# A change to a kernel

A Trainium2 kernel in Tile. Each change is traced through the code before it is run; then its result is given, and at the end why.

## The inputs

From the reference program:

~~~python
D_MODEL = 1024
BATCH = 1
SEQ = 1024
DEPTH = 1
DEC_BATCH = 8
DEC_SEQ = 1
PAST_LEN = 8192
PAGE_SIZE = 128
CONF_CH = D_MODEL // 2
CONF_KW = 31
N_HEADS = 4
HEAD_K = 128
HEAD_V = 128
QK_DIM = N_HEADS * HEAD_K
V_DIM = N_HEADS * HEAD_V
QKV_DIM = 2 * QK_DIM + V_DIM
SHORT_KW = 4
CHUNK = 64
D_FF = -(-(8 * D_MODEL) // (3 * 256)) * 256
RMS_EPS = 1e-6
LN_EPS = 1e-5
O_GLU_A = CONF_CH
O_GLU_B = 2 * CONF_CH
O_QKV = O_GLU_B + QKV_DIM
O_Z = O_QKV + V_DIM
O_BETA = O_Z + N_HEADS
O_ALPHA = O_BETA + N_HEADS
O_MERGE_A = O_ALPHA + D_MODEL
IN_DIM = O_MERGE_A + D_MODEL
kernel_name = "hybrid_conformer_gdn_adaln_step"
_first_inputs = setup_inputs
_narrow_inputs = setup_inputs
~~~

The reference program's inputs, by name, type and shape:

~~~text
x_prompt: float32 [1, 1024, 1024]
x_sample: float32 [8, 1, 1024]
c_prompt: float32 [1, 1024]
c_sample: float32 [8, 1024]
state_conformer_conv: float32 [1, 8, 30, 512]
state_short_conv: float32 [1, 8, 3, 1536]
state_delta: float32 [1, 8, 4, 128, 128]
w_ada: float32 [1, 1024, 6144]
b_ada: float32 [1, 6144]
norm1_g: float32 [1, 1024]
w_in: float32 [1, 1024, 5128]
conf_dw_w: float32 [1, 31, 512]
conf_dw_b: float32 [1, 512]
conf_ln_g: float32 [1, 512]
conf_ln_b: float32 [1, 512]
w_conf_out: float32 [1, 512, 1024]
short_conv_w: float32 [1, 4, 1536]
a_log: float32 [1, 4]
dt_bias: float32 [1, 4]
delta_norm_g: float32 [1, 128]
w_delta_out: float32 [1, 512, 1024]
w_merge_out: float32 [1, 1024, 1024]
norm2_g: float32 [1, 1024]
w_ffn_in: float32 [1, 1024, 5632]
w_ffn_out: float32 [1, 2816, 1024]
final_norm_g: float32 [1024]
~~~

## The kernel

This version passes the check below.

~~~python
from contextlib import ExitStack
import numpy as np
import concourse.bass as bass
import concourse.tile as tile
from concourse import mybir
from concourse._compat import with_exitstack
from concourse.masks import make_identity
F32 = mybir.dt.float32
F32R = mybir.dt.float32r
AF = mybir.ActivationFunctionType
ALU = mybir.AluOpType
AX = mybir.AxisListType
PSUM = bass.MemoryType.PSUM
DRAM = bass.MemoryType.DRAM
P = 128
NP = 1024
NS = 8
T = NP + NS
NCH = T // 3
KD = 8
NH = 4
NCK = 8
KW = 31
SW = 4
NF = 22
RMS_EPS = 1e-6
LN_EPS = 1e-5
FGROUPS = (6, 6, 5, 5)
NHALF = 8
_PAR = [("g1", 8), ("g2", 8), ("gf", 8), ("bada", 48), ("cdw", 4 * KW), ("cdb", 4),
        ("clg", 4), ("clb", 4), ("scw", 12 * SW), ("dng", 1), ("alog", 4), ("dtb", 4)]
POFF = {}
_o = 0
for _n, _w in _PAR:
    POFF[_n] = (_o, _w)
    _o += _w
NPAR = _o
GLU_A, GLU_B, QT0, KT0, VT0, ZT0, MA0, MB0 = 0, 4, 8, 12, 16, 20, 24, 32
@with_exitstack
def trunk_step(ctx, tc, I, O):
    nc = tc.nc
    V, A, G, PE, SP = nc.vector, nc.scalar, nc.gpsimd, nc.tensor, nc.sync
    cst = ctx.enter_context(tc.tile_pool(name="cst", bufs=1))
    hp = ctx.enter_context(tc.tile_pool(name="hp", bufs=16))
    dp = ctx.enter_context(tc.tile_pool(name="dp", bufs=14))
    fp = ctx.enter_context(tc.tile_pool(name="fp", bufs=6))
    up_ = ctx.enter_context(tc.tile_pool(name="up", bufs=2))
    wp = ctx.enter_context(tc.tile_pool(name="wp", bufs=2))
    tp = ctx.enter_context(tc.tile_pool(name="tp", bufs=NHALF))
    cp = ctx.enter_context(tc.tile_pool(name="cp", bufs=3))
    sm = ctx.enter_context(tc.tile_pool(name="sm", bufs=2))
    pp = ctx.enter_context(tc.tile_pool(name="pp", bufs=8, space=PSUM))
    dr = ctx.enter_context(tc.tile_pool(name="dr", bufs=1, space=DRAM))
    def slot_h(name, dt=F32):
        return hp.tile([P, T], dt, tag="h", name=name)
    def slot(name, dt=F32):
        return dp.tile([P, T], dt, tag="d", name=name)
    def slot_f(name, dt=F32):
        return fp.tile([P, T], dt, tag="f", name=name)
    def slot_u(name, dt=F32):
        return up_.tile([P, NP + 30], dt, tag="u", name=name)
    def bank(name):
        return pp.tile([P, 512], F32, tag="ps", name=name)
    def half(name):
        return tp.tile([P, 512], F32, tag="t", name=name)
    def chunk(name):
        return cp.tile([P, NCH], F32, tag="c", name=name)
    ident = cst.tile([P, P], F32, name="ident")
    make_identity(nc, ident)
    ones = cst.tile([P, 32], F32, name="ones")
    V.memset(ones, 1.0)
    sel = cst.tile([P, P], F32, name="sel")
    V.memset(sel, 0.0)
    for g in range(4):
        V.memset(sel[32 * g:32 * g + 1, :], 1.0)
    eps6 = cst.tile([P, 1], F32, name="eps6")
    V.memset(eps6, RMS_EPS)
    eps5 = cst.tile([P, 1], F32, name="eps5")
    V.memset(eps5, LN_EPS)
    par = cst.tile([P, NPAR], F32, name="par")
    cT = cst.tile([P, KD, 32], F32, name="cT")
    SP.dma_start(cT, I["cT"])
    A.activation(cT, cT, AF.Silu)
    def pr(name, i, n=1):
        o = POFF[name][0]
        return par[:, o + i:o + i + n]
    mods = cst.tile([P, 6, KD, 9], F32, name="mods")
    SH1, SC1, GT1, SH2, SC2, GT2 = range(6)
    def split(dst_hi, dst_lo, src):
        A.activation(dst_hi, src, AF.Copy)
        G.tensor_tensor(dst_lo, src, dst_hi.bitcast(F32), ALU.subtract)
    def vsplit(dst_hi, dst_lo, src):
        A.activation(dst_hi, src, AF.Copy)
        V.tensor_tensor(dst_lo, src, dst_hi.bitcast(F32), ALU.subtract)
    def weights(src, n):
        raw = wp.tile([P, 1024], F32, tag="raw", name="raw", bufs=1)
        SP.dma_start(raw[:, :n], src)
        hi = wp.tile([P, 1024], F32R, tag="hi", name="whi")
        lo = wp.tile([P, 1024], F32R, tag="lo", name="wlo")
        split(hi[:, :n], lo[:, :n], raw[:, :n])
        return hi, lo
    def passes(w, xs, k, off):
        hi, lo = w
        s = slice(off + k * P, off + k * P + P)
        return ((hi[:, s], xs[k][0]), (hi[:, s], xs[k][1]), (lo[:, s], xs[k][0]))
    def product(w, xs, nk, n, off=0, name="mm"):
        ps = bank(name)
        i, last = 0, 3 * nk - 1
        for k in range(nk):
            for l, r in passes(w, xs, k, off):
                PE.matmul(ps[:, :NCH], l, r[:, n * NCH:(n + 1) * NCH], start=i == 0, stop=i == last)
                i += 1
        return ps
    def rows_sum(srcs, c0, c1):
        w4 = (c1 - c0) // 4
        ps = bank("rs")
        for i, s in enumerate(srcs):
            for g in range(4):
                PE.matmul(ps[32 * g:32 * g + 32, :w4], ones, s[:, c0 + g * w4:c0 + (g + 1) * w4],
                          start=i == 0, stop=i == len(srcs) - 1)
        return ps, w4
    def rows_bcast(dst, rows, c0, w4):
        for g in range(4):
            ps = bank("rb")
            PE.matmul(ps[:, :w4], sel[32 * g:32 * g + 32, :], rows[32 * g:32 * g + 32, :w4],
                      start=True, stop=True)
            A.activation(dst[:, c0 + g * w4:c0 + (g + 1) * w4], ps[:, :w4], AF.Copy)
    def rstd(dst, srcs, c0, c1, n, eps):
        ps, w4 = rows_sum(srcs, c0, c1)
        r = half("rr")
        A.activation(r[:, :w4], ps[:, :w4], AF.Sqrt, scale=1.0 / n, bias=eps)
        V.reciprocal(r[:, :w4], r[:, :w4])
        rows_bcast(dst, r, c0, w4)
    def ada_out(ps, n, dsts):
        rw = half("adr")
        A.activation(rw[:, :n], ps[:, :n], AF.Copy)
        for j in range(n // P):
            pt = bank("adt")
            PE.transpose(pt[:, :P], rw[:, j * P:(j + 1) * P], ident)
            for g in range(4):
                mod, kt = dsts[g][j]
                V.tensor_scalar(mods[:, mod, kt, :], pt[:, 32 * g:32 * g + 9],
                                pr("bada", mod * KD + kt), None, ALU.add)
    def ada_round(srcs, n, dsts, pool_tile):
        ps = bank("ada")
        per = 1024 // (4 * n)
        for d in range(KD // per):
            raw = pool_tile()
            SP.dma_start(raw[:, :1024], srcs[d])
            for kk in range(per):
                k = d * per + kk
                for g in range(4):
                    c = kk * 4 * n + g * n
                    PE.matmul(ps[32 * g:32 * g + 32, :n], cT[:, k, :], raw[:, c:c + n],
                              start=k == 0, stop=k == KD - 1)
        ada_out(ps, n, dsts)
    x = [slot(f"x{k}") for k in range(KD)]
    for k in range(KD):
        SP.dma_start(x[k], I["x"][:, k, :])
    SP.dma_start(par, I["par"])
    sq = []
    for k in range(KD):
        s = slot_f("sq")
        A.activation(s, x[k], AF.Square)
        sq.append(s)
    rb = slot("rb1")
    rstd(rb, sq, 0, T, 1024.0, eps6)
    a1 = cst.tile([P, KD, 9], F32, name="a1")
    hs = [(slot_h(f"hh{k}", F32R), slot_h(f"hl{k}", F32R)) for k in range(KD)]
    def modulate(xk, r, a_, sh, hi, lo, tmp, c0, c1):
        p1 = min(c1, NP)
        V.scalar_tensor_tensor(tmp[:, c0:p1], xk[:, c0:p1], a_[:, 0:1], r[:, c0:p1], ALU.mult, ALU.mult)
        if c1 > NP:
            s = slice(NP, T)
            V.tensor_tensor(tmp[:, s], xk[:, s], r[:, s], ALU.mult)
            V.tensor_tensor(tmp[:, s], tmp[:, s], a_[:, 1:9], ALU.mult)
            V.tensor_tensor(tmp[:, s], tmp[:, s], sh[:, 1:9], ALU.add)
        A.activation(tmp[:, c0:p1], tmp[:, c0:p1], AF.Identity, bias=sh[:, 0:1])
        A.activation(hi[:, c0:c1], tmp[:, c0:c1], AF.Copy)
        V.tensor_tensor(lo[:, c0:c1], tmp[:, c0:c1], hi[:, c0:c1].bitcast(F32), ALU.subtract)
    for j in range(4):
        ada_round([I["wada1"][j, d] for d in range(4)], P,
                  [[(SC1, 2 * j)], [(SH1, 2 * j)], [(SC1, 2 * j + 1)], [(SH1, 2 * j + 1)]],
                  lambda: slot("adw"))
        for k in (2 * j, 2 * j + 1):
            V.tensor_scalar(a1[:, k, :], mods[:, SC1, k, :], 1.0, pr("g1", k), ALU.add, ALU.mult)
            modulate(x[k], rb, a1[:, k, :], mods[:, SH1, k, :], hs[k][0], hs[k][1], slot_f("ht"), 0, T)
    hb, lb = weights(I["wba"], KD * 8)
    ba_ps = [bank("ba") for _ in range(3)]
    w0 = weights(I["win"][KT0], 1024)
    k0_ps = [bank("k0") for _ in range(3)]
    for k in range(KD):
        for n in range(3):
            for i, (l, r) in enumerate(((hb, 0), (hb, 1), (lb, 0))):
                PE.matmul(ba_ps[n][:8, :NCH], l[:, k * 8:k * 8 + 8], hs[k][r][:, n * NCH:(n + 1) * NCH],
                          start=k == 0 and i == 0, stop=k == KD - 1 and i == 2)
        for n in range(3):
            for i, (l, r) in enumerate(passes(w0, hs, k, 0)):
                PE.matmul(k0_ps[n][:, :NCH], l, r[:, n * NCH:(n + 1) * NCH],
                          start=k == 0 and i == 0, stop=k == KD - 1 and i == 2)
    ba = slot_f("ba")
    for n in range(3):
        A.activation(ba[:8, n * NCH:(n + 1) * NCH], ba_ps[n][:8, :NCH], AF.Copy)
    bat = cst.tile([P, 8, 9], F32, name="bat")
    V.memset(bat, 0.0)
    bps = bank("bat")
    for c in range(NCK):
        PE.transpose(bps[:, c * 8:c * 8 + 8], ba[:8, c * P:(c + 1) * P], ident[:8, :8])
    PE.transpose(bps[:8, 64:72], ba[:8, NP:T], ident[:8, :8])
    V.tensor_copy(bat[:, :, 0:8], bps[:, 0:64].rearrange("p (c e) -> p e c", e=8))
    V.tensor_copy(bat[:8, :, 8], bps[:8, 64:72])
    gt = half("gates")
    triu = gt[:, 0:P]
    V.memset(triu, 1.0)
    G.affine_select(triu, triu, [[1, P]], ALU.is_ge, 0.0, base=0, channel_multiplier=-1)
    ax, eg_, den, z_, z2_, ser = (gt[:, P + 36 * i:P + 36 * i + 36].rearrange("p (h c) -> p h c", h=NH)
                                  for i in range(6))
    beta = cst.tile([P, NH, 9], F32, name="beta")
    A.activation(beta, bat[:, 0:4, :], AF.Sigmoid)
    def bc9(ap):
        return ap.unsqueeze(2).to_broadcast([P, NH, 9])
    V.tensor_tensor(ax, bat[:, 4:8, :], bc9(pr("dtb", 0, 4)), ALU.add)
    V.tensor_scalar(eg_, ax, -1.0, None, ALU.mult)
    V.tensor_tensor(eg_, eg_, ax, ALU.min)
    A.activation(eg_, eg_, AF.Exp)
    V.tensor_scalar(den, eg_, 2.0, None, ALU.add)
    V.reciprocal(den, den)
    V.tensor_tensor(z_, eg_, den, ALU.mult)
    V.tensor_tensor(z2_, z_, z_, ALU.mult)
    V.tensor_scalar(ser, z2_, 2.0 / 17, 2.0 / 15, ALU.mult, ALU.add)
    for d in (13, 11, 9, 7, 5, 3, 1):
        V.tensor_tensor(ser, ser, z2_, ALU.mult)
        V.tensor_scalar(ser, ser, 2.0 / d, None, ALU.add)
    V.tensor_tensor(ser, ser, z_, ALU.mult)
    V.scalar_tensor_tensor(ser, ax, 0.0, ser, ALU.max, ALU.add)
    nea = cst.tile([P, NH], F32, name="nea")
    A.activation(nea, pr("alog", 0, 4), AF.Exp)
    V.tensor_scalar(nea, nea, -1.0, None, ALU.mult)
    gg = cst.tile([P, 32], F32, name="gg")
    V.tensor_tensor(gg.rearrange("p (h c) -> p h c", h=NH), ser[:, :, 0:8],
                    nea.unsqueeze(2).to_broadcast([P, NH, 8]), ALU.mult)
    bg = cst.tile([P, NH, 2], F32, name="bg")
    V.tensor_copy(bg[:, :, 0], beta[:, :, 8])
    V.tensor_tensor(bg[:, :, 1], ser[:, :, 8], nea, ALU.mult)
    gps = bank("gc")
    PE.matmul(gps[:32, :P], gg, triu, start=True, stop=True)
    gch = half("gcT")
    gcT = gch[:32, :P]
    V.tensor_copy(gcT, gps[:32, :P])
    gcd = dr.tile([32, P], F32, name="gcd")
    SP.dma_start(gcd, gcT)
    gps2 = bank("gct")
    PE.transpose(gps2[:, :32], gcT, ident[:32, :32])
    gct = cst.tile([P, 32], F32, name="gct")
    V.tensor_copy(gct, gps2[:, :32])
    glast = cst.tile([P, 32], F32, name="glast")
    SP.dma_start(glast, gcd[:, P - 1:P].rearrange("c o -> o c").partition_broadcast(P))
    egc = cst.tile([P, 32], F32, name="egc")
    A.activation(egc, gct, AF.Exp)
    negc = cst.tile([P, 32], F32, name="negc")
    V.tensor_scalar(negc, egc, -1.0, None, ALU.mult)
    kde = cst.tile([P, 32], F32, name="kde")
    V.tensor_tensor(kde, glast, gct, ALU.subtract)
    A.activation(kde, kde, AF.Exp)
    egl = cst.tile([P, 32], F32, name="egl")
    A.activation(egl, glast, AF.Exp)
    xs4 = cst.tile([P, 12, NS, SW], F32, name="xs4")
    SP.dma_start(xs4[:, :, :, 0:3], I["sshort"])
    nsp = cst.tile([P, 12, 3], F32, name="nsp")
    def qkv_tile(mt, ps3=None):
        i = mt - QT0
        w = None if ps3 else weights(I["win"][mt], 1024)
        R = slot_f("R")
        V.memset(R[:, 0:3], 0.0)
        for n in range(3):
            ps = ps3[n] if ps3 else product(w, hs, KD, n)
            e = NCH if n < 2 else NCH - NS
            A.activation(R[:, 3 + n * NCH:3 + n * NCH + e], ps[:, :e], AF.Copy)
            if n == 2:
                V.tensor_copy(xs4[:, i, :, 3], ps[:, e:NCH])
        V.tensor_copy(nsp[:, i, :], R[:, NP:NP + 3])
        acc = slot("cv")
        V.tensor_scalar(acc[:, :NP], R[:, 0:NP], pr("scw", i * SW), None, ALU.mult)
        for t in range(1, SW):
            V.scalar_tensor_tensor(acc[:, :NP], R[:, t:t + NP], pr("scw", i * SW + t), acc[:, :NP],
                                   ALU.mult, ALU.add)
        A.activation(acc[:, :NP], acc[:, :NP], AF.Silu)
        return acc
    sk, rq, rqe, wj = (cst.tile([P, 32], F32, name=n_) for n_ in ("sk", "rq", "rqe", "wj"))
    ss = cst.tile([P, NH, 2, 8], F32, name="ss")
    pd = dr.tile([P, NCK, 3, NH * P], F32, name="pd")
    md, xd, ud = (dr.tile([4, NH, NCK, 32, 32], F32, name=n_) for n_ in ("md", "xd", "ud"))
    kT, M = [], []
    def diag(t_, r, cols):
        return t_[r, :NP].rearrange("p (c i) -> p c i", c=NCK)[:, :, cols]
    def blk(t_, c4):
        return t_[:, c4:c4 + 4].unsqueeze(2).to_broadcast([P, 4, P])
    def c4v(ap):
        return ap.rearrange("p (c e) -> p c e", c=4)
    for h in range(NH):
        kh = qkv_tile(KT0 + h, k0_ps if h == 0 else None)
        qh = qkv_tile(QT0 + h)
        vh = qkv_tile(VT0 + h)
        kT.append(kh)
        nps = bank("ns")
        for i, s in enumerate((kh, qh)):
            t_ = slot_f("nsq")
            A.activation(t_[:, :NP], s[:, :NP], AF.Square)
            for g in range(4):
                PE.matmul(nps[32 * g:32 * g + 32, i * 256:(i + 1) * 256], ones, t_[:, g * 256:(g + 1) * 256],
                          start=True, stop=True)
        rw = half("nr")
        A.activation(rw, nps, AF.Copy)
        ntp = bank("nt")
        for i in range(4):
            PE.transpose(ntp[:, i * P:(i + 1) * P], rw[:, i * P:(i + 1) * P], ident)
        V.tensor_copy(ss[:, h].rearrange("p i (g f) -> p i f g", f=2),
                      ntp.rearrange("p (i f g e) -> p i f g e", i=2, f=2, g=4)[:, :, :, :, 0])
        hc = slice(8 * h, 8 * h + 8)
        A.activation(sk[:, hc], ss[:, h, 0, :], AF.Sqrt, bias=eps6)
        A.activation(rq[:, hc], ss[:, h, 1, :], AF.Sqrt, bias=eps6)
        V.reciprocal(rq[:, hc], rq[:, hc])
        V.tensor_scalar(rq[:, hc], rq[:, hc], float(P) ** -0.5, None, ALU.mult)
        V.tensor_tensor(rqe[:, hc], rq[:, hc], egc[:, hc], ALU.mult)
        V.tensor_scalar(wj[:, hc], ss[:, h, 0, :], RMS_EPS, None, ALU.add)
        V.reciprocal(wj[:, hc], wj[:, hc])
        V.tensor_tensor(wj[:, hc], wj[:, hc], beta[:, h, 0:8], ALU.mult)
        Mh = slot(f"M{h}")
        M.append(Mh)
        SP.dma_start(pd[:, :, 0, h * P:(h + 1) * P], qh[:, :NP].rearrange("p (c e) -> p c e", c=NCK))
        for hf in range(2):
            c0 = 8 * h + 4 * hf
            em = half("em")
            SP.dma_start(em, gcd[c0:c0 + 4, :].rearrange("c t -> (c t)").partition_broadcast(P))
            V.tensor_tensor(c4v(em), c4v(em), blk(gct, c0), ALU.subtract)
            G.affine_select(c4v(em), c4v(em), [[0, 4], [1, P]], ALU.is_ge, -1.0e4, base=0,
                            channel_multiplier=-1)
            A.activation(em, em, AF.Exp)
            mp, qp, vp = bank("mp"), bank("qp"), bank("vp")
            for c in range(4):
                cs = slice((4 * hf + c) * P, (4 * hf + c + 1) * P)
                b_ = slice(c * P, (c + 1) * P)
                PE.matmul(mp[:, b_], kh[:, cs], kh[:, cs], start=True, stop=True)
                PE.matmul(qp[:, b_], kh[:, cs], qh[:, cs], start=True, stop=True)
            for c in range(4):
                cs = slice((4 * hf + c) * P, (4 * hf + c + 1) * P)
                PE.transpose(vp[:, c * P:(c + 1) * P], vh[:, cs], ident)
            pt_ = half("pt")
            V.tensor_tensor(pt_, qp, em, ALU.mult)
            SP.dma_start(pd[:, 4 * hf:4 * hf + 4, 1, h * P:(h + 1) * P], c4v(pt_))
            for c in range(4):
                cs = slice((4 * hf + c) * P, (4 * hf + c + 1) * P)
                b_ = slice(c * P, (c + 1) * P)
                V.scalar_tensor_tensor(Mh[:, cs], mp[:, b_], wj[:, c0 + c:c0 + c + 1], em[:, b_],
                                       ALU.mult, ALU.mult)
                A.activation(vh[:, cs], vp[:, b_], AF.Copy, scale=sk[:, c0 + c:c0 + c + 1])
        SP.dma_start(pd[:, :, 2, h * P:(h + 1) * P], vh[:, :NP].rearrange("p (c e) -> p c e", c=NCK))
        for a in range(4):
            r = slice(32 * a, 32 * a + 32)
            SP.dma_start(md[a, h].rearrange("c p i -> p c i"), diag(Mh, r, r))
    D, X, Tm = slot("D"), slot("X"), slot("Xt")
    SP.dma_start(D[:, :1024], md.rearrange("a h c p i -> (a h c) (p i)"))
    V.memset(X[:, :1024], 0.0)
    X3 = X[:, :1024].rearrange("p (i e) -> p i e", i=32)
    D3 = D[:, :1024].rearrange("p (j i) -> p j i", j=32)
    V.memset(X[:, 0:1024:33], 1.0)
    T3 = Tm[:, :1024].rearrange("p (i e) -> p i e", i=32)
    for j in range(31):
        n = 31 - j
        V.tensor_tensor(T3[:, :n, :j + 1], D3[:, j, j + 1:].unsqueeze(2).to_broadcast([P, n, j + 1]),
                        X3[:, j, :j + 1].unsqueeze(1).to_broadcast([P, n, j + 1]), ALU.mult)
        V.tensor_tensor(X3[:, j + 1:, :j + 1], X3[:, j + 1:, :j + 1], T3[:, :n, :j + 1], ALU.subtract)
    V.tensor_copy(T3, X3.rearrange("p i e -> p e i"))
    TT = []
    for h in range(NH):
        t_ = slot(f"TT{h}")
        V.memset(t_[:, :NP], 0.0)
        TT.append(t_)
    flat = "a h c p i -> (a h c) (p i)"
    SP.dma_start(xd.rearrange(flat), X[:, :1024])
    SP.dma_start(ud.rearrange(flat), Tm[:, :1024])
    for h in range(NH):
        for a in range(4):
            r = slice(32 * a, 32 * a + 32)
            for dst, src in ((M[h], xd), (TT[h], ud)):
                SP.dma_start(diag(dst, r, r), src[a, h].rearrange("c p i -> p c i"))
    for h in range(NH):
        for b in range(2):
            r0, r1 = slice(64 * b, 64 * b + 32), slice(64 * b + 32, 64 * b + 64)
            wps = bank("w32")
            for c in range(NCK):
                o = c * P
                PE.matmul(wps[r1, c * 32:c * 32 + 32], M[h][r0, o + r1.start:o + r1.stop],
                          M[h][r0, o + r0.start:o + r0.stop], start=True, stop=True)
            W = half("W32")
            A.activation(W[r1, :256], wps[r1, :256], AF.Copy)
            zqs = bank("z32")
            for c in range(NCK):
                o = c * P
                PE.matmul(zqs[r0, c * 32:c * 32 + 32], W[r1, c * 32:c * 32 + 32],
                          TT[h][r1, o + r1.start:o + r1.stop], start=True, stop=True)
            A.activation(diag(TT[h], r0, r1), zqs[r0, :256].rearrange("p (c i) -> p c i", c=NCK), AF.Copy,
                         scale=-1.0)
            if b == 0:
                zps = bank("y32")
                for c in range(NCK):
                    o = c * P
                    PE.matmul(zps[r1, c * 32:c * 32 + 32], TT[h][r1, o + r1.start:o + r1.stop],
                              W[r1, c * 32:c * 32 + 32], start=True, stop=True)
                A.activation(diag(M[h], r1, r0), zps[r1, :256].rearrange("p (c i) -> p c i", c=NCK), AF.Copy,
                             scale=-1.0)
                V.memset(diag(M[h], r0, r1), 0.0)
    s0, s1 = slice(0, 64), slice(64, 128)
    for h in range(NH):
        wps = bank("w64")
        for c in range(NCK):
            o = c * P
            PE.matmul(wps[s1, c * 64:c * 64 + 64], M[h][s0, o + 64:o + 128], M[h][s0, o:o + 64],
                      start=True, stop=True)
        W = half("W64")
        A.activation(W[s1, :], wps[s1, :], AF.Copy)
        zqs = bank("y64")
        for c in range(NCK):
            o = c * P
            PE.matmul(zqs[s0, c * 64:c * 64 + 64], W[s1, c * 64:c * 64 + 64], TT[h][s1, o + 64:o + 128],
                      start=True, stop=True)
        A.activation(diag(TT[h], s0, s1), zqs[s0, :].rearrange("p (c i) -> p c i", c=NCK), AF.Copy, scale=-1.0)
    S = cst.tile([P, 512], F32, name="S")
    oss = cst.tile([P, 32], F32, name="oss")
    ov = M
    oss3 = oss.rearrange("p (h c) -> p h c", h=NH)
    def h4(ap):
        return ap.rearrange("p (h e) -> p h e", h=NH)
    for c in range(NCK):
        cs = slice(c * P, (c + 1) * P)
        def col(t_, h):
            return t_[:, 8 * h + c:8 * h + c + 1]
        qc, pc, vc = half("qc"), half("pc"), half("vc")
        for i, t_ in enumerate((qc, pc, vc)):
            if i or c:
                SP.dma_start(t_, pd[:, c, i, :])
        kp = bank("kp")
        for h in range(NH):
            PE.transpose(kp[:, h * P:(h + 1) * P], kT[h][:, cs], ident)
        kd = half("kd")
        V.tensor_tensor(h4(kd), h4(kp), kde[:, c:32:8].unsqueeze(2).to_broadcast([P, NH, P]), ALU.mult)
        if c:
            ks = bank("ks")
            for h in range(NH):
                e = slice(h * P, (h + 1) * P)
                PE.matmul(ks[:, e], kT[h][:, cs], S[:, e], start=True, stop=True)
                V.scalar_tensor_tensor(vc[:, e], ks[:, e], col(negc, h), vc[:, e], ALU.mult, ALU.add)
            qs = bank("qs")
            t1 = half("t1")
            for h in range(NH):
                e = slice(h * P, (h + 1) * P)
                PE.matmul(qs[:, e], qc[:, e], S[:, e], start=True, stop=True)
                A.activation(t1[:, e], qs[:, e], AF.Copy, scale=col(rqe, h))
        ty = bank("ty")
        vh = half("vh")
        for h in range(NH):
            e = slice(h * P, (h + 1) * P)
            PE.matmul(ty[:, e], TT[h][:, cs], vc[:, e], start=True, stop=True)
            A.activation(vh[:, e], ty[:, e], AF.Copy, scale=col(wj, h))
        ds_ = bank("ds")
        for h in range(NH):
            e = slice(h * P, (h + 1) * P)
            PE.matmul(ds_[:, e], kd[:, e], vh[:, e], start=True, stop=True)
            if c:
                V.scalar_tensor_tensor(S[:, e], S[:, e], col(egl, h), ds_[:, e], ALU.mult, ALU.add)
            else:
                V.tensor_copy(S[:, e], ds_[:, e])
        po = bank("po")
        for h in range(NH):
            e = slice(h * P, (h + 1) * P)
            end_pe = PE.matmul(po[:, e], pc[:, e], vh[:, e], start=True, stop=True)
            if c:
                V.scalar_tensor_tensor(ov[h][:, cs], po[:, e], col(rq, h), t1[:, e], ALU.mult, ALU.add)
            else:
                V.tensor_scalar(ov[h][:, cs], po[:, e], col(rq, h), None, ALU.mult)
        osq = half("osq")
        for h in range(NH):
            e = slice(h * P, (h + 1) * P)
            A.activation(osq[:, e], ov[h][:, cs], AF.Square)
        end_v = V.tensor_reduce(oss3[:, :, c], h4(osq), AX.X, ALU.add)
    end_sp = SP.dma_start(O["ndp"], S)
    SP.dma_start(O["nsp"], nsp)
    us = slot_f("us")[:, :4 * NS * KW].rearrange("p (m b t) -> p m b t", m=4, b=NS)
    SP.dma_start(us[:, :, :, 0:KW - 1], I["sconf"])
    ca = []
    for m in range(4):
        wb = weights(I["win"][GLU_B + m], 1024)
        sgm = [chunk("sgm") for _ in range(3)]
        for n in range(3):
            ps = product(wb, hs, KD, n)
            A.activation(sgm[n], ps[:, :NCH], AF.Sigmoid)
        wa = weights(I["win"][GLU_A + m], 1024)
        u = slot_u("u")
        V.memset(u[:, 0:30], 0.0)
        for n in range(3):
            ps = product(wa, hs, KD, n)
            e = NCH if n < 2 else NCH - NS
            V.tensor_tensor(u[:, 30 + n * NCH:30 + n * NCH + e], ps[:, :e], sgm[n][:, :e], ALU.mult)
            if n == 2:
                V.tensor_tensor(us[:, m, :, KW - 1], ps[:, e:NCH], sgm[n][:, e:NCH], ALU.mult)
        SP.dma_start(O["ncp"][:, m, :], u[:, NP:NP + 30])
        acc = slot_f("ca")
        V.tensor_scalar(acc[:, :NP], u[:, 0:NP], pr("cdw", m * KW), pr("cdb", m), ALU.mult, ALU.add)
        for t in range(1, KW):
            V.scalar_tensor_tensor(acc[:, :NP], u[:, t:t + NP], pr("cdw", m * KW + t), acc[:, :NP],
                                   ALU.mult, ALU.add)
        ca.append(acc)
    SP.dma_start(O["ncs"], us[:, :, :, 1:KW])
    for m in range(4):
        t_ = half("cs")
        t3 = t_[:, :NS * KW].rearrange("p (b t) -> p b t", b=NS)
        V.tensor_tensor(t3, us[:, m], pr("cdw", m * KW, KW).unsqueeze(1).to_broadcast([P, NS, KW]), ALU.mult)
        V.tensor_reduce(ca[m][:, NP:T], t3, AX.X, ALU.add)
        V.tensor_scalar(ca[m][:, NP:T], ca[m][:, NP:T], pr("cdb", m), None, ALU.add)
    for i, mod in enumerate((GT1, SC2, SH2, GT2)):
        ada_round([I["wada2"][i, d] for d in range(KD)], 256,
                  [[(mod, 2 * g), (mod, 2 * g + 1)] for g in range(4)],
                  lambda: wp.tile([P, 1024], F32, tag="raw", name="raw", bufs=1))
    with tc.issue_after(end_v.ins), tc.issue_after(end_sp.ins):
        SP.dma_start(O["nss"], xs4[:, :, :, 1:4])
        sch = half("sc")
        sc = sch[:, :12 * NS * SW].rearrange("p (m b t) -> p m b t", m=12, b=NS)
        scw = pr("scw", 0, 12 * SW).rearrange("p (m t) -> p m t", t=SW).unsqueeze(2)
        for m in range(12):
            V.tensor_tensor(sc[:, m], xs4[:, m], scw[:, m].to_broadcast([P, NS, SW]), ALU.mult)
        ys = cst.tile([P, 12, NS], F32, name="ys")
        V.tensor_reduce(ys, sc, AX.X, ALU.add)
        A.activation(ys, ys, AF.Silu)
        pads = half("pads")
        V.memset(pads, 0.0)
        pad3 = pads.rearrange("p (i r) -> p i r", r=32)
        V.tensor_copy(pad3[:, 0:12, :NS], ys)
        pkt = bank("pkt")
        for i, src in enumerate((4, 0, 8)):
            for h in range(NH):
                PE.matmul(pkt[32 * h:32 * h + 32, i * P:(i + 1) * P], pad3[:, src + h, :], ident,
                          start=True, stop=True)
        smr, smt = half("smr"), half("smt")
        kr, vn, egs, scr = (smr[:, i * P:(i + 1) * P] for i in range(4))
        qr, vr, os_, dg = (smt[:, i * P:(i + 1) * P] for i in range(4))
        V.tensor_copy(kr, pkt[:, 0:P])
        V.tensor_copy(qr, pkt[:, P:2 * P])
        V.tensor_copy(vr, pkt[:, 2 * P:3 * P])
        srow = cst.tile([P, 8], F32, name="srow")
        V.memset(srow, 0.0)
        for h in range(NH):
            SP.dma_start(srow[32 * h:32 * h + 8, 0:2], bg[:8, h, :])
        skq = bank("skq")
        for h in range(NH):
            kq = half("kq")
            V.memset(kq, 0.0)
            V.tensor_copy(kq[:, 0:232:33], ys[:, 4 + h, :])
            V.tensor_copy(kq[:, 256:488:33], ys[:, h, :])
            kq4 = kq.rearrange("p (i b r) -> p i b r", i=2, b=NS)
            st = [half("sd") for _ in range(2)]
            for q2 in range(2):
                SP.dma_start(st[q2], I["sdelta"][:, h, q2 * 512:(q2 + 1) * 512])
            for i in range(2):
                for b in range(NS):
                    PE.matmul(skq[32 * h:32 * h + 32, i * P:(i + 1) * P], kq4[:, i, b, :],
                              st[b // 4][:, b % 4 * P:(b % 4 + 1) * P], start=b == 0, stop=b == NS - 1)
        V.tensor_tensor(scr, kr, kr, ALU.mult)
        V.tensor_reduce(srow[:, 2:3], scr, AX.X, ALU.add)
        V.tensor_tensor(scr, qr, qr, ALU.mult)
        V.tensor_reduce(srow[:, 3:4], scr, AX.X, ALU.add)
        V.tensor_tensor(scr, kr, qr, ALU.mult)
        V.tensor_reduce(srow[:, 4:5], scr, AX.X, ALU.add)
        rk2 = cst.tile([P, 2], F32, name="rk2")
        A.activation(rk2, srow[:, 2:4], AF.Sqrt, bias=eps6)
        V.reciprocal(rk2, rk2)
        V.tensor_scalar(rk2[:, 1:2], rk2[:, 1:2], float(P) ** -0.5, None, ALU.mult)
        sg = cst.tile([P, 4], F32, name="sg")
        A.activation(sg[:, 0:1], srow[:, 1:2], AF.Exp)
        V.scalar_tensor_tensor(sg[:, 1:2], sg[:, 0:1], -1.0, rk2[:, 0:1], ALU.mult, ALU.mult)
        V.scalar_tensor_tensor(vn, skq[:, 0:P], sg[:, 1:2], vr, ALU.mult, ALU.add)
        V.tensor_scalar(vn, vn, srow[:, 0:1], None, ALU.mult)
        V.tensor_tensor(sg[:, 2:3], srow[:, 4:5], rk2[:, 0:1], ALU.mult)
        V.tensor_tensor(sg[:, 2:3], sg[:, 2:3], rk2[:, 1:2], ALU.mult)
        V.tensor_tensor(sg[:, 3:4], sg[:, 0:1], rk2[:, 1:2], ALU.mult)
        V.tensor_scalar(os_, vn, sg[:, 2:3], None, ALU.mult)
        V.scalar_tensor_tensor(os_, skq[:, P:2 * P], sg[:, 3:4], os_, ALU.mult, ALU.add)
        V.tensor_tensor(scr, os_, os_, ALU.mult)
        sos = cst.tile([P, 1], F32, name="sos")
        V.tensor_reduce(sos, scr, AX.X, ALU.add)
        A.activation(sos, sos, AF.Sqrt, scale=1.0 / P, bias=eps6)
        V.reciprocal(sos, sos)
        V.tensor_scalar(os_, os_, sos[:, 0:1], None, ALU.mult)
        ops = bank("ops")
        PE.transpose(ops[:, :P], os_, ident)
        oTs = cst.tile([P, NH, NS], F32, name="oTs")
        V.tensor_copy(oTs, ops[:, :P].rearrange("p (h r) -> p h r", h=NH)[:, :, :NS])
        V.tensor_scalar(kr, kr, rk2[:, 0:1], None, ALU.mult)
        V.tensor_scalar(dg, ident, sg[:, 0:1], None, ALU.mult)
        V.memset(scr, 1.0)
        egp = bank("egp")
        PE.matmul(egp[:, :P], scr, dg, start=True, stop=True)
        V.tensor_copy(egs, egp[:, :P])
        hot = cst.tile([P, NS], F32, name="hot")
        V.tensor_reduce(hot, ident.rearrange("p (h r) -> p r h", h=NH)[:, :NS, :], AX.X, ALU.add)
        for q2 in range(2):
            vm = half("vm")
            V.tensor_tensor(c4v(vm), vn.unsqueeze(1).to_broadcast([P, 4, P]),
                            hot[:, 4 * q2:4 * q2 + 4].unsqueeze(2).to_broadcast([P, 4, P]), ALU.mult)
            for h in range(NH):
                up = bank("up")
                PE.matmul(up, kr[32 * h:32 * h + 32, :], vm[32 * h:32 * h + 32, :], start=True, stop=True)
                st = half("st2")
                SP.dma_start(st, I["sdelta"][:, h, q2 * 512:(q2 + 1) * 512])
                for b in range(4):
                    e = slice(b * P, (b + 1) * P)
                    cl = 32 * h + 4 * q2 + b
                    V.scalar_tensor_tensor(st[:, e], st[:, e], egs[:, cl:cl + 1], up[:, e], ALU.mult, ALU.add)
                SP.dma_start(O["nds"][:, h, q2 * 512:(q2 + 1) * 512], st)
    ta = []
    with tc.issue_after(end_pe.ins):
        for m in range(KD):
            wm = weights(I["win"][MA0 + m], 1024)
            t_ = slot("ta")
            for n in range(3):
                ps = product(wm, hs, KD, n)
                A.activation(t_[:, n * NCH:(n + 1) * NCH], ps[:, :NCH], AF.Sigmoid)
            ta.append(t_)
    ps, w4 = rows_sum(ca, 0, T)
    mr = half("mr")
    A.activation(mr[:, :w4], ps[:, :w4], AF.Copy, scale=1.0 / 512)
    mu = slot_u("mu")
    rows_bcast(mu, mr, 0, w4)
    sq = []
    for m in range(4):
        V.tensor_tensor(ca[m], ca[m], mu[:, :T], ALU.subtract)
        s = slot_f("csq")
        A.activation(s, ca[m], AF.Square)
        sq.append(s)
    rc = slot_u("rc")
    rstd(rc, sq, 0, T, 512.0, eps5)
    cas = []
    for m in range(4):
        V.tensor_tensor(ca[m], ca[m], rc[:, :T], ALU.mult)
        A.activation(ca[m], ca[m], AF.Silu, scale=pr("clg", m), bias=pr("clb", m))
        sl = (slot_f, slot, slot_f, slot_u)[m]
        hi, lo = sl("cah", F32R), sl("cal", F32R)
        split(hi[:, :T], lo[:, :T], ca[m])
        cas.append((hi, lo))
    wc = None
    for m in range(KD):
        if m % 2 == 0:
            wc = weights(I["wco"][m // 2], 1024)
        for n in range(3):
            ps = product(wc, cas, 4, n, off=(m % 2) * 512)
            c = slice(n * NCH, (n + 1) * NCH)
            V.tensor_tensor(ta[m][:, c], ta[m][:, c], ps[:, :NCH], ALU.mult)
    ro = cst.tile([P, 32], F32, name="ro")
    A.activation(ro, oss, AF.Sqrt, scale=1.0 / P, bias=eps6)
    V.reciprocal(ro, ro)
    os2 = []
    for h in range(NH):
        og = slot_f("og")
        for hf in range(2):
            op = bank("op")
            for c in range(4):
                cc = 4 * hf + c
                cs = slice(cc * P, (cc + 1) * P)
                V.tensor_scalar(ov[h][:, cs], ov[h][:, cs], ro[:, 8 * h + cc:8 * h + cc + 1], None, ALU.mult)
                PE.transpose(op[:, c * P:(c + 1) * P], ov[h][:, cs], ident)
            A.activation(og[:, hf * 512:(hf + 1) * 512], op, AF.Copy, scale=pr("dng", 0))
        A.activation(og[:, NP:T], oTs[:, h, :], AF.Copy, scale=pr("dng", 0))
        w = weights(I["win"][ZT0 + h], 1024)
        sl = slot if h < 3 else slot_u
        hi, lo = sl("oh", F32R), sl("ol", F32R)
        for n in range(3):
            c = slice(n * NCH, (n + 1) * NCH)
            ps = product(w, hs, KD, n)
            z = chunk("z")
            A.activation(z, ps[:, :NCH], AF.Silu)
            V.tensor_tensor(og[:, c], og[:, c], z, ALU.mult)
            vsplit(hi[:, c], lo[:, c], og[:, c])
        os2.append((hi, lo))
    sbs, wd = {}, {}
    def merge_gate(m):
        wm = weights(I["win"][MB0 + m], 1024)
        sbs[m] = slot_f("sb")
        for n in range(3):
            ps = product(wm, hs, KD, n)
            A.activation(sbs[m][:, n * NCH:(n + 1) * NCH], ps[:, :NCH], AF.Sigmoid)
    def second(m):
        if m % 2 == 0:
            wd[0] = weights(I["wdo"][m // 2], 1024)
        for n in range(3):
            ps = product(wd[0], os2, 4, n, off=(m % 2) * 512)
            c = slice(n * NCH, (n + 1) * NCH)
            V.tensor_tensor(sbs[m][:, c], sbs[m][:, c], ps[:, :NCH], ALU.mult)
            V.tensor_tensor(ta[m][:, c], ta[m][:, c], sbs[m][:, c], ALU.add)
    AHEAD = 3
    for m in range(KD + AHEAD):
        if m < KD:
            merge_gate(m)
        if m >= AHEAD:
            second(m - AHEAD)
    ms = []
    for m in range(KD):
        hi, lo = slot_h("mh", F32R), slot_h("ml", F32R)
        for n in range(3):
            c = slice(n * NCH, (n + 1) * NCH)
            vsplit(hi[:, c], lo[:, c], ta[m][:, c])
        ms.append((hi, lo))
    x2 = [(slot_f if k < 6 else slot_u)(f"x2{k}") for k in range(KD)]
    for k in range(KD):
        SP.dma_start(x2[k][:, :T], I["x"][:, k, :])
    def residual(xk, ps, gate, c0, c1):
        p1 = min(c1, NP)
        V.scalar_tensor_tensor(xk[:, c0:p1], ps[:, :p1 - c0], gate[:, 0:1], xk[:, c0:p1], ALU.mult, ALU.add)
        if c1 > NP:
            t_ = sm.tile([P, NS], F32, tag="rs8", name="rs8")
            V.tensor_tensor(t_, ps[:, NP - c0:c1 - c0], gate[:, 1:9], ALU.mult)
            V.tensor_tensor(xk[:, NP:T], xk[:, NP:T], t_, ALU.add)
    for m in range(KD):
        w = weights(I["wmo"][m], 1024)
        for n in range(3):
            ps = product(w, ms, KD, n)
            residual(x2[m], ps, mods[:, GT1, m, :], n * NCH, (n + 1) * NCH)
    a2 = a1
    for k in range(KD):
        V.tensor_scalar(a2[:, k, :], mods[:, SC2, k, :], 1.0, pr("g2", k), ALU.add, ALU.mult)
    sq = []
    for k in range(KD):
        s = slot("sq2")
        A.activation(s, x2[k][:, :T], AF.Square)
        sq.append(s)
    rb2 = slot("rb2")
    rstd(rb2, sq, 0, T, 1024.0, eps6)
    h2 = []
    for k in range(KD):
        hi, lo = slot_h("h2h", F32R), slot_h("h2l", F32R)
        modulate(x2[k], rb2, a2[:, k, :], mods[:, SH2, k, :], hi, lo, slot("h2t"), 0, T)
        h2.append((hi, lo))
    f0 = 0
    for nf in FGROUPS:
        act = []
        for f in range(f0, f0 + nf):
            wg = weights(I["wfi"][f], 1024)
            wu = weights(I["wfi"][NF + f], 1024)
            hi, lo = slot("ah", F32R), slot("al", F32R)
            gs = [chunk("gs") for _ in range(3)]
            for n in range(3):
                ps = product(wg, h2, KD, n)
                A.activation(gs[n], ps[:, :NCH], AF.Silu)
            for n in range(3):
                c = slice(n * NCH, (n + 1) * NCH)
                ps = product(wu, h2, KD, n)
                V.tensor_tensor(gs[n], gs[n], ps[:, :NCH], ALU.mult)
                A.activation(hi[:, c], gs[n], AF.Copy)
                V.tensor_tensor(lo[:, c], gs[n], hi[:, c].bitcast(F32), ALU.subtract)
            act.append((hi, lo))
        for m in range(KD):
            w = weights(I["wfo"][m][:, f0 * P:(f0 + nf) * P], nf * P)
            for n in range(3):
                ps = product(w, act, nf, n)
                residual(x2[m], ps, mods[:, GT2, m, :], n * NCH, (n + 1) * NCH)
        f0 += nf
    sq = []
    for k in range(KD):
        s = slot("sq3")
        A.activation(s, x2[k][:, :T], AF.Square)
        sq.append(s)
    rb3 = slot("rb3")
    rstd(rb3, sq, 0, T, 1024.0, eps6)
    for k in range(KD):
        V.scalar_tensor_tensor(x2[k][:, :T], x2[k][:, :T], pr("gf", k), rb3, ALU.mult, ALU.mult)
        SP.dma_start(O["y"][:, k, :], x2[k][:, :T])
_OUTS = {"y": (P, KD, T), "ncp": (P, 4, 30), "ncs": (P, 4, NS, 30), "nsp": (P, 12, 3), "nss": (P, 12, NS, 3),
         "ndp": (P, NH * P), "nds": (P, NH, NS * P)}
def _layout(i):
    def f(a):
        return np.asarray(a)
    def cols(v, n):
        return f(v).reshape(n, P).T
    def tiles(w, mt=P):
        w = f(w)
        k, n = w.shape
        return np.ascontiguousarray(
            w.reshape(k // P, P, n // mt, mt).transpose(2, 1, 0, 3).reshape(n // mt, P, (k // P) * mt))
    d = {}
    xa = np.concatenate([f(i["x_prompt"])[0], f(i["x_sample"])[:, 0]], 0)
    d["x"] = np.ascontiguousarray(xa.reshape(T, KD, P).transpose(2, 1, 0))
    c9 = np.concatenate([f(i["c_prompt"]), f(i["c_sample"])], 0)
    cT = np.zeros((P, KD, 32), np.float32)
    cT[:, :, :9] = c9.reshape(9, KD, P).transpose(2, 1, 0)
    d["cT"] = cT
    par = {
        "g1": cols(i["norm1_g"][0], 8), "g2": cols(i["norm2_g"][0], 8), "gf": cols(i["final_norm_g"], 8),
        "bada": cols(i["b_ada"][0], 48),
        "cdw": f(i["conf_dw_w"])[0].reshape(KW, 4, P).transpose(2, 1, 0).reshape(P, 4 * KW),
        "cdb": cols(i["conf_dw_b"][0], 4), "clg": cols(i["conf_ln_g"][0], 4), "clb": cols(i["conf_ln_b"][0], 4),
        "scw": f(i["short_conv_w"])[0].reshape(SW, 12, P).transpose(2, 1, 0).reshape(P, 12 * SW),
        "dng": f(i["delta_norm_g"])[0].reshape(P, 1),
        "alog": np.repeat(f(i["a_log"])[0][None], P, 0), "dtb": np.repeat(f(i["dt_bias"])[0][None], P, 0),
    }
    d["par"] = np.ascontiguousarray(np.concatenate([par[n] for n, _ in _PAR], 1))
    wa = f(i["w_ada"])[0].reshape(KD, P, 6, KD, P)
    a = wa[:, :, 0:2][:, :, ::-1]
    a = a.reshape(4, 2, P, 2, 4, 2, P)
    d["wada1"] = np.ascontiguousarray(a.transpose(4, 0, 2, 1, 5, 3, 6).reshape(4, 4, P, 1024))
    b = wa[:, :, [2, 4, 3, 5]].reshape(KD, P, 4, 1024)
    d["wada2"] = np.ascontiguousarray(b.transpose(2, 0, 1, 3))
    w = f(i["w_in"])[0]
    zq = 1024 + 1536 + 512
    main = np.concatenate([w[:, :zq], w[:, zq + 8:]], 1)
    d["win"] = tiles(main)
    d["wba"] = tiles(w[:, zq:zq + 8], 8)[0]
    for n, s in (("wco", "w_conf_out"), ("wdo", "w_delta_out")):
        t = tiles(f(i[s])[0])
        d[n] = np.ascontiguousarray(t.reshape(4, 2, P, 512).transpose(0, 2, 1, 3).reshape(4, P, 1024))
    d["wmo"] = tiles(f(i["w_merge_out"])[0])
    d["wfi"] = tiles(f(i["w_ffn_in"])[0])
    d["wfo"] = tiles(f(i["w_ffn_out"])[0])
    d["sconf"] = np.ascontiguousarray(f(i["state_conformer_conv"])[0].reshape(NS, KW - 1, 4, P).transpose(3, 2, 0, 1))
    d["sshort"] = np.ascontiguousarray(f(i["state_short_conv"])[0].reshape(NS, SW - 1, 12, P).transpose(3, 2, 0, 1))
    d["sdelta"] = np.ascontiguousarray(f(i["state_delta"])[0].transpose(2, 1, 0, 3).reshape(P, NH, NS * P))
    return d
def kernel(**inputs):
    import concourse.bacc as _bacc
    import concourse.tile as _tile
    from concourse.bass_utils import run_bass_kernel_spmd as _run
    nc = _bacc.Bacc("TRN2", target_bir_lowering=False, num_devices=1)
    arrays, I, O = {}, {}, {}
    for n, a in _layout(inputs).items():
        arrays[f"in_{n}_dram"] = a
        I[n] = nc.dram_tensor(f"in_{n}_dram", a.shape, mybir.dt.from_np(a.dtype), kind="ExternalInput").ap()
    for n, s in _OUTS.items():
        O[n] = nc.dram_tensor(f"out_{n}_dram", s, F32, kind="ExternalOutput").ap()
    with _tile.TileContext(nc, schedule_with_timeline_sim=True) as tc:
        trunk_step(tc, I, O)
    r = _run(nc, [arrays], core_ids=[0]).results[0]
    g = {n: np.asarray(r[f"out_{n}_dram"]) for n in _OUTS}
    y = g["y"].transpose(2, 1, 0).reshape(T, KD * P)
    return (
        np.ascontiguousarray(y[:NP])[None],
        np.ascontiguousarray(y[NP:])[:, None],
        np.ascontiguousarray(g["ncp"].transpose(2, 1, 0).reshape(1, 1, KW - 1, 512)),
        np.ascontiguousarray(g["ncs"].transpose(2, 3, 1, 0).reshape(1, NS, KW - 1, 512)),
        np.ascontiguousarray(g["nsp"].transpose(2, 1, 0).reshape(1, 1, SW - 1, 1536)),
        np.ascontiguousarray(g["nss"].transpose(2, 3, 1, 0).reshape(1, NS, SW - 1, 1536)),
        np.ascontiguousarray(g["ndp"].reshape(P, NH, P).transpose(1, 0, 2))[None, None],
        np.ascontiguousarray(g["nds"].reshape(P, NH, NS, P).transpose(2, 1, 0, 3))[None],
    )
~~~

## The check

Each version is built for the chip and then run in the instruction-level simulator with its race detector on. The run must end, and the outputs must be finite and agree with the reference within bounds. A version can fail by a data race, a semaphore race, a deadlock, NaN or inf, wrong values, a read of memory that it has not written, or a refusal by the build. The simulator fills memory that was never written with NaN and refuses most reads of bytes that still belong to an earlier tile. Tile gives a tile its slot at its first write; tiles of one tag take their slots in the order in which the code first writes them, while other ready work may be reordered; a deadlock over slots is found when the kernel is built. The race detector takes semaphore waits and drains, with what follows from them, as order. Queue order serves between TensorE's matmuls and transposes, except in the row-tile case below; on another engine it does not order a compute instruction's write after an earlier compute instruction's read, whatever the distance. It also counts as data races, when nothing orders them, two engines on one PSUM bank and 32-partition quadrant, reads included; two matmuls from different row tiles of one tiling mode into one bank and quadrant; and two Pool instructions in which different Q7 cores both read or both write the same 16 partitions, the cores being counted from each operand's start partition. A wait on an engine's compute instruction covers its earlier compute instructions. Most reads of SBUF or PSUM bytes last written under another tensor's name are refused, padding included.

## Change 1, to the kernel above

~~~diff
--- before.py
+++ after.py
@@ -25,8 +25,8 @@
 NF = 22
 RMS_EPS = 1e-6
 LN_EPS = 1e-5
-FGROUPS = (6, 6, 5, 5)
-NHALF = 8
+FGROUPS = (7, 7, 7, 1)
+NHALF = 5
 _PAR = [("g1", 8), ("g2", 8), ("gf", 8), ("bada", 48), ("cdw", 4 * KW), ("cdb", 4),
         ("clg", 4), ("clb", 4), ("scw", 12 * SW), ("dng", 1), ("alog", 4), ("dtb", 4)]
 POFF = {}
@@ -42,14 +42,18 @@
     V, A, G, PE, SP = nc.vector, nc.scalar, nc.gpsimd, nc.tensor, nc.sync
     cst = ctx.enter_context(tc.tile_pool(name="cst", bufs=1))
     hp = ctx.enter_context(tc.tile_pool(name="hp", bufs=16))
-    dp = ctx.enter_context(tc.tile_pool(name="dp", bufs=14))
+    dp = ctx.enter_context(tc.tile_pool(name="dp", bufs=12))
+    lp = ctx.enter_context(tc.tile_pool(name="lp", bufs=2))
+    kp_ = ctx.enter_context(tc.tile_pool(name="kp", bufs=1))
     fp = ctx.enter_context(tc.tile_pool(name="fp", bufs=6))
     up_ = ctx.enter_context(tc.tile_pool(name="up", bufs=2))
     wp = ctx.enter_context(tc.tile_pool(name="wp", bufs=2))
     tp = ctx.enter_context(tc.tile_pool(name="tp", bufs=NHALF))
     cp = ctx.enter_context(tc.tile_pool(name="cp", bufs=3))
     sm = ctx.enter_context(tc.tile_pool(name="sm", bufs=2))
-    pp = ctx.enter_context(tc.tile_pool(name="pp", bufs=8, space=PSUM))
+    pp = ctx.enter_context(tc.tile_pool(name="pp", bufs=3, space=PSUM))
+    pg = ctx.enter_context(tc.tile_pool(name="pg", bufs=4, space=PSUM))
+    pk = ctx.enter_context(tc.tile_pool(name="pk", bufs=1, space=PSUM))
     dr = ctx.enter_context(tc.tile_pool(name="dr", bufs=1, space=DRAM))
     def slot_h(name, dt=F32):
         return hp.tile([P, T], dt, tag="h", name=name)
@@ -60,7 +64,13 @@
     def slot_u(name, dt=F32):
         return up_.tile([P, NP + 30], dt, tag="u", name=name)
     def bank(name):
+        return pg.tile([P, 512], F32, tag="pg", name=name)
+    def bank_m(name):
         return pp.tile([P, 512], F32, tag="ps", name=name)
+    def bank_k(name):
+        return pk.tile([P, 512], F32, tag="pk", name=name)
+    def slot_l(name, dt=F32):
+        return lp.tile([P, T], dt, tag="l", name=name)
     def half(name):
         return tp.tile([P, 512], F32, tag="t", name=name)
     def chunk(name):
@@ -104,7 +114,7 @@
         s = slice(off + k * P, off + k * P + P)
         return ((hi[:, s], xs[k][0]), (hi[:, s], xs[k][1]), (lo[:, s], xs[k][0]))
     def product(w, xs, nk, n, off=0, name="mm"):
-        ps = bank(name)
+        ps = bank_m(name)
         i, last = 0, 3 * nk - 1
         for k in range(nk):
             for l, r in passes(w, xs, k, off):
@@ -135,7 +145,7 @@
         rw = half("adr")
         A.activation(rw[:, :n], ps[:, :n], AF.Copy)
         for j in range(n // P):
-            pt = bank("adt")
+            pt = bank_k("adt")
             PE.transpose(pt[:, :P], rw[:, j * P:(j + 1) * P], ident)
             for g in range(4):
                 mod, kt = dsts[g][j]
@@ -188,7 +198,7 @@
     hb, lb = weights(I["wba"], KD * 8)
     ba_ps = [bank("ba") for _ in range(3)]
     w0 = weights(I["win"][KT0], 1024)
-    k0_ps = [bank("k0") for _ in range(3)]
+    k0_ps = [bank_m("k0") for _ in range(3)]
     for k in range(KD):
         for n in range(3):
             for i, (l, r) in enumerate(((hb, 0), (hb, 1), (lb, 0))):
@@ -435,14 +445,16 @@
         cs = slice(c * P, (c + 1) * P)
         def col(t_, h):
             return t_[:, 8 * h + c:8 * h + c + 1]
-        qc, pc, vc = half("qc"), half("pc"), half("vc")
-        for i, t_ in enumerate((qc, pc, vc)):
-            if i or c:
-                SP.dma_start(t_, pd[:, c, i, :])
-        kp = bank("kp")
+        ld = slot_l("ld")
+        pc, vc = ld[:, 0:512], ld[:, 512:1024]
+        SP.dma_start(ld[:, :1024], pd[:, c, 1:3, :].rearrange("p i e -> p (i e)"))
+        if c:
+            qc = kp_.tile([P, 512], F32, tag="qc", name="qc")
+            SP.dma_start(qc, pd[:, c, 0, :])
+        kp = bank_k("kp")
         for h in range(NH):
             PE.transpose(kp[:, h * P:(h + 1) * P], kT[h][:, cs], ident)
-        kd = half("kd")
+        kd = kp_.tile([P, 512], F32, tag="kd", name="kd", bufs=2)
         V.tensor_tensor(h4(kd), h4(kp), kde[:, c:32:8].unsqueeze(2).to_broadcast([P, NH, P]), ALU.mult)
         if c:
             ks = bank("ks")
@@ -744,7 +756,8 @@
         for f in range(f0, f0 + nf):
             wg = weights(I["wfi"][f], 1024)
             wu = weights(I["wfi"][NF + f], 1024)
-            hi, lo = slot("ah", F32R), slot("al", F32R)
+            sl = slot_l if f - f0 == 6 else slot
+            hi, lo = sl("ah", F32R), sl("al", F32R)
             gs = [chunk("gs") for _ in range(3)]
             for n in range(3):
                 ps = product(wg, h2, KD, n)
~~~

### Trace

**Step 1. The diff in order.**
- Constants: `FGROUPS` becomes (7, 7, 7, 1), whose sum is 22 = NF. `NHALF` goes from 8 to 5 (tag "t", 2048 B per slot).
- Pools: `dp` goes from 14 to 12 slots of tag "d". New `lp` has 2 slots of [P, T] and new `kp_` has 1 buffer by default. PSUM splits into `pp` 3, `pg` 4 and `pk` 1.
- Helpers: `bank` now takes from `pg`. `bank_m` (pp), `bank_k` (pk) and `slot_l` (lp) are new.
- `product` uses `bank_m`, `ada_out` uses `bank_k` for "adt", and `k0_ps` uses `bank_m`.
- Chunk loop: `pc` and `vc` become halves of one `ld` tile filled by one DMA. `qc` exists only for c > 0, in `kp_`. `kp` moves to `pk`, and `kd` to `kp_` with 2 buffers.
- FFN: the seventh pair of a group takes `slot_l`.

**Step 2. Space.** Tag "d" loses 2 × 4128 B and `lp` adds 2 × 4128 B, so that nets to zero. Tag "t" loses 3 × 2048 B, while `kp_` adds 2048 (qc) + 2 × 2048 (kd) = 6144 B, again net zero. PSUM is 3 + 4 + 1 = 8 banks of 2 KiB, which is what a partition has. Space gives no refusal.

**Step 3. The new DMA.** `pd[:, c, 1:3, :]` has shape [128, 2, 512]. Its i step is 512 elements and e is contiguous, so `p i e -> p (i e)` merges to 1024. Index 1 is what `pt_` wrote and index 2 is what `vh` wrote, giving `pc = ld[:, 0:512]` and `vc = ld[:, 512:1024]`. Both were stored for every h and both hf. At c = 0 the old code also skipped `qc`, and every use of `qc` stands under `if c:`. Legal and fully written.

**Step 4. PSUM tags.** `ba_ps` takes 3 of pg's 4 and `k0_ps` takes all 3 of pp. The first `product` afterwards needs a pp bank, which `A.activation(R...)` frees in the first `qkv_tile`. In the chunk loop, ks, qs, ty, ds and po rotate through 4; each is evacuated by V or A work that depends on no later pg bank. In `ada_round`, the accumulating bank is in pg and "adt" in pk, so they cannot block each other. In the decode block, `skq` has its last read before ops is first written, and ops, egp and up rotate through pg. Nothing sticks.

**Step 5. Tag "t" at 5.** The tightest place is the decode block: `smr` and `smt` are held for long, then `kq` and two `sd` tiles, which makes 5. `sc` is freed by the reduction to `ys`, and `pads` by the `pkt` matmuls, both before anything that depends on `kq`. Within each head the matmuls free `kq` and both `sd`. Later `smr`, `smt`, `vm` and `st2` make 4. Five slots suffice here.

**Step 6. Tag "d", early part.** x0..x7 plus rb1 make 9, leaving 3 for "adw". Each "adw" is freed by its matmuls. At head 3: kT 4, M 4, qh and vh make 10. Then kT 4 + M 4 + D + X + Xt = 11, and TT0 makes 12. TT1 takes D's slot once the j loop is over. TT2 and TT3 need X and Xt, whose last readers are the DMAs `SP.dma_start(xd..., X)` and `(ud..., Tm)`, printed after the TT memsets. Those DMAs are not first writes of tag "d" and depend on no TT tile, so they are ready work and may be issued ahead. That gives kT 4 + M 4 + TT 4 = 12, exactly full. `ld` is in its own pool, so the chunk loop runs.

**Step 7. Tag "d" around ta and cas.** After the chunk loop kT and TT die, which leaves `ov = M` with 4. `t_ = slot("ta")` adds 8, making 12. Then `sl = (slot_f, slot, slot_f, slot_u)[m]` at m = 1 asks for two more d slots, cah and cal. Is that already a deadlock? An ov slot frees once its transposes into `op` are done. Those need only pg banks and `ro`, not a cas tile. Head 0 uses two op banks and head 1 two more, so all four pg banks can be filled although `og` itself must queue behind cah and cal on tag "f". So ov[0] and ov[1] can be released by reordered work, and cah/cal can take their slots. The suspicion is not conclusive at this place.

**Step 8. Tag "d" at the gated outputs.** `sl = slot if h < 3 else slot_u`, then `hi, lo = sl("oh", F32R), sl("ol", F32R)`. Heads 0, 1 and 2 need 6 d slots. Suppose the most favourable case: all ov, cah and cal are gone. The 8 ta tiles remain. Heads 0 and 1 take 4, making 12. Head 2's "oh" is a thirteenth and its "ol" a fourteenth.

Who can release one? The oh/ol pairs are read by `product(wd[0], os2, 4, n, ...)` in `second(m)` for every m up to 7, and k runs over all four entries of `os2`, head 2 included. The ta tiles are rewritten in `second(m)` by `V.tensor_tensor(ta[m][:, c], ta[m][:, c], sbs[m][:, c], ALU.add)`, and last read by `vsplit(hi[:, c], lo[:, c], ta[m][:, c])`. Even ta[0] can therefore be freed only after second(0), which needs head 2's hi and lo. Those wait for a slot. The cycle is: head 2's oh slot, then a release of ta or of an earlier oh/ol, then second(m), then os2[2].

Could reordering escape it? All 8 ta tiles are first written before any oh, because one tag keeps code order. No data-free path ends a ta tile early. With the former 14 slots the count was 8 + 6 = 14, exactly enough; 12 is short by two. `lp` has two idle slots at this point, but `slot` never draws on them.

**Step 9. Remaining hunks.** In the FFN, 6 pairs take 12 d slots and the seventh pair takes 2 l slots, so a group of 7 fits once h2t and rb2 are gone. `f0 * P:(f0 + nf) * P` is at most 896 wide, under 1024. The last group starts at 21 and is one tile. No fault there.

**Step 10. Weighing.** The cycle in step 8 holds on every schedule and is met when slots are assigned, during the build, before any simulation. Step 7 is a tight point that may or may not block earlier, with the same class of result. Space, operands and the DMA view give no refusal ahead of it. The forecast is a slot deadlock on tag "d".

Verdict before the run: it deadlocks (chance of passing: 3 in 100).

### Result

The version deadlocked.

~~~text
DeadlockException: Deadlock detected!
Tile oh_5862 (needed by I-5892, InstActivation from kernel.py::103) is waiting for a slot of tag 'd' of pool 'dp' (bufs=12); all of that tag's slots are held by oh_5622, oh_5742, ol_5623, ol_5743, ta_4456, ta_4541, ta_4626, ta_4711, ta_4796, ta_4881, ta_4966, ta_5051.
Tile x26_7208 (needed by I-7216, InstDMACopy from kernel.py::725) is waiting for a slot of tag 'u' of pool 'up' (bufs=2); all of that tag's slots are held by oh_5982, ol_5983.
Tile mm_6472 (needed by I-6473, InstMatmult from kernel.py::121) is waiting for a slot of tag 'ps' of pool 'pp' (bufs=3); all of that tag's slots are held by mm_6420, mm_6435, mm_6450.
Tile raw_6680 (needed by I-6681, InstDMACopy from kernel.py::107) is waiting for a slot of tag 'raw' (without tag= or offset=, a tile's tag is its name) of pool 'wp' (bufs=1); all of that tag's slots are held by raw_6595.
Tile whi_6597 (needed by I-6599, InstActivation from kernel.py::100) is waiting for a slot of tag 'hi' of pool 'wp' (bufs=2); all of that tag's slots are held by whi_6416, whi_6467.
If the tiles on a line above must be live at the same time, raise bufs= for their tag or give some of them another tag.
  line 849, in kernel: with _tile.TileContext(nc, schedule_with_timeline_sim=True) as tc:
~~~

## Trying a fix

Step 8 found it: `oh_5862` is head 2's "oh", and the twelve holders in `dp` are the eight ta tiles and the oh/ol pairs of heads 0 and 1. Head 2's pair needs slots elsewhere; both `lp` slots are idle between the chunk loop and the FFN.

~~~diff
--- before.py
+++ after.py
@@ -683,5 +683,5 @@
         A.activation(og[:, NP:T], oTs[:, h, :], AF.Copy, scale=pr("dng", 0))
         w = weights(I["win"][ZT0 + h], 1024)
-        sl = slot if h < 3 else slot_u
+        sl = (slot, slot, slot_l, slot_u)[h]
         hi, lo = sl("oh", F32R), sl("ol", F32R)
         for n in range(3):
~~~

Tag "d" then peaks at 8 ta + 4 = 12. Tag "l" gets exactly two tiles, after the last `ld` is read and before the FFN's seventh pair, which follows `second(7)`. Both have shape [P, T], and the three column slices write all 1032 columns, so space and coverage stay unchanged. The remaining risk is a fault that the deadlock hid in the FFN groups of 7; by count, 12 "d" and 2 "l" suffice there. Chance of passing: 90 in 100.

The patched version passed the check.

The run confirms that tag "d" fits once head 2's pair lives in `lp`, and that the deadlock hid no further fault that the check reports; it does not cover a chip, where the patched version was not run. The patch cures the fault for the check: the two tiles get real space, all pool sizes and the groups of 7 stay, and nothing of the change is given up.

## Why change 1 failed

The rule comes from the message: a slot of the tag must be free before the waiting tile's first write, and here none can become free, because every holder is kept for `second`, which itself needs the waiting tile. In the starting kernel `bufs=14` protected the same lines. The other lines of the message are likely work backed up behind this wait.

On a chip. The build stops while the instructions are being ordered, so no program exists and nothing reaches a chip.

The trace in hindsight. Step 8 decided it, and its count holds.

Step 7 left open whether `cah`/`cal` at m = 1 would block earlier, beside 4 `ov` and 8 `ta`. The result settles it: neither appears among the holders or waiters, and the pairs of heads 0 and 1, which come later in that tag, already hold slots, so that point was passed. The patched version leaves the `cah`/`cal` line as it was and passes. The step 5 and step 6 counts are consistent with the message, which shows no wait on tag 't' and none earlier on 'd'.

To carry over. When a change lowers `bufs` of a tag, add up the tiles of that tag live together at every phase that uses it, not only where the edit is. Follow the tiles held until a consumer that needs all of them, as `second` needs every entry of `os2`.
